# A change to a kernel

A Trainium2 kernel in raw Bass. Each change is traced through the code before it is run; then its result is given, and at the end why.

## The inputs

From the reference program:

~~~python
D_MODEL = 1024
BATCH = 1
SEQ = 512
DEPTH = 1
HEAD_DIM = 64
ATTN_HEADS = 8
ATTN_WIDTH = ATTN_HEADS * HEAD_DIM
ROPE_DIM = HEAD_DIM // 4
ROPE_THETA = 500000.0
DILATED_PATTERNS = ((128, 1), (512, 4), (2048, 16))
HG_HEADS = 4
HG_EXPAND = 128
HG_VDIM = 128
HG_KDIM = HG_HEADS * HG_EXPAND
HG_WIDTH = HG_HEADS * HG_VDIM
HG_CHUNK = 64
MIX_WIDTH = ATTN_WIDTH + HG_WIDTH
IN_SIZES = (ATTN_WIDTH, ATTN_WIDTH, ATTN_WIDTH, HG_KDIM, HG_KDIM, HG_WIDTH, HG_WIDTH)
IN_COLS = sum(IN_SIZES)
D_FF = 2816
EPS = 1e-6
NEG_INF = -1e30
DEPTH_2 = 2
N_HEADS = 8
N_KV = 2
HPG = N_HEADS // N_KV
ATTN_W = N_HEADS * HEAD_DIM
KV_W = N_KV * HEAD_DIM
CONV_CH = D_MODEL - ATTN_W
CONV_W = 3
D_MIX = ATTN_W + CONV_CH
CMP_BLOCK = 32
CMP_STRIDE = 16
CMP_HIDDEN = 256
SEL_BLOCK = 64
SEL_TOPN = 16
WINDOW = 512
WIN_QBLOCK = 128
SEL_QCHUNK = 64
N_EXPERTS = 8
TOP_K = 2
D_FF_EXPERT = 1408
N_DENSE = (DEPTH_2 + 1) // 2
N_MOE = DEPTH_2 // 2
ALPHA = (2 * DEPTH_2) ** 0.25
LN_EPS = 1e-5
def setup_inputs(seed=0):
    out = dict(first_inputs(seed))
    for name, value in second_inputs(seed + 1).items():
        if name != "x":
            out[name + "_2"] = value
    return out
def setup_inputs(seed=0):
    import zlib
    import numpy as np
    out = dict(_drawn_inputs(seed))
    spreads = {}
    factors = {'ffn1_norm': 3.188,
     'q_norm': 8.0,
     'k_norm': 8.0,
     'hg_out_norm': 4.497,
     'ffn2_norm': 5.525,
     'cmp_pos_2': 5.023,
     'cmp_b1_2': 8.0,
     'cmp_b2_2': 8.0}
    for name, (base, spread) in spreads.items():
        noise = np.random.default_rng([zlib.crc32(name.encode()), seed]).standard_normal(out[name].shape)
        drawn = base * np.exp(spread * noise) if base else spread * noise
        out[name] = jnp.asarray(drawn.astype(out[name].dtype))
    for name, factor in factors.items():
        out[name] = (out[name] * factor).astype(out[name].dtype)
    return out
~~~

## The kernel

This version passes the check below. Parts that the changes do not touch are left out, as marked.

~~~python
from contextlib import ExitStack
import numpy as np
import concourse.bass as bass
from concourse import mybir
F32 = mybir.dt.float32
F32R = mybir.dt.float32r
I32 = mybir.dt.int32
U32 = mybir.dt.uint32
ALU = mybir.AluOpType
ACT = mybir.ActivationFunctionType
AX = mybir.AxisListType
P = 128
S = 512
NT = S // P
D = 1024
KD = D // P
FF = 2816 // P
FF_PARTS = (12, 10)
HD = 64
# ... lines 20 to 22 left out
LN_EPS = 1e-5
# ... lines 24 to 28 left out
ALPHA = 4.0 ** 0.25
NE = 8
FE = 1408 // P
# ... lines 32 to 35 left out
EXTRA = (2 * S - NE) // CAP
# ... lines 37 to 46 left out
RAWS, SPLITS = 6, 3
MTAB = (("iota", WIDE), ("upper", P), ("ones", P), ("iota8", NE), ("fold", NE), ("ids", NT), ("empty", 2), ("stretch", 2),
# ... lines 49 to 56 stand in the diff
             ("hg_out_norm", 1), ("lb_logits", 8), ("ln_in_g", 8), ("ln_in_b", 8)]
    for l in range(2):
        names += [(f"ln1_g{l}", 8), (f"ln1_b{l}", 8), (f"ln2_g{l}", 8), (f"ln2_b{l}", 8),
                  (f"conv{l}", 12), (f"cmp_b1{l}", 4), (f"cmp_b2k{l}", 1)]
    for name, n in names:
        col[name] = (at, n)
# ... lines 63 to 69 stand in the diff
        sizes.extend(item_sizes)
    def ffn(name):
        for part, n in enumerate(FF_PARTS):
            stage(f"{name}_up{part}", [ITEM] * n)
            stage(f"{name}_down{part}", [2 * n * TILE] * 4)
    ffn("ffn1")
    stage("inh", [ITEM] * 6)
    stage("tokh", [ITEM] * 2)
    stage("inq", [ITEM] * 4)
    stage("tokv", [ITEM] * 2)
# ... lines 80 to 100 stand in the diff
        def sem(name):
            return ctx.enter_context(nc.semaphore(name))
        consts = sb("consts", [P, NCONST])
        vecs = sb("vecs", [P, NVEC])
        stack1 = ExitStack()
        xT = sb("xT", [P, KD, S], on=stack1)
        xh = sb("xh", [P, KD, S], F32R, on=stack1)
        xl = sb("xl", [P, KD, S], F32R, on=stack1)
# ... lines 109 to 111 left out
        rstd = sb("rstd", [P, S], on=stack1)
        with ExitStack() as ffn_scope:
            ah = sb("ah", [P, max(FF_PARTS), S], F32R, on=ffn_scope)
            al = sb("al", [P, max(FF_PARTS), S], F32R, on=ffn_scope)
            silu_t = sb("silu_t", [P, 2, S], on=ffn_scope)
            gated = sb("gated", [P, 2, S], on=ffn_scope)
            sq = sb("sq", [P, 4, S], on=ffn_scope)
            ssum = sb("ssum", [P, S], on=ffn_scope)
            scaled = sb("scaled", [P, 2, 2, S], on=ffn_scope)
# ... lines 121 to 171 left out
        with ExitStack() as moe:
# ... lines 173 to 192 left out
            mtab = sb("mtab", [P, sum(w for _, w in MTAB)], on=moe)
# ... lines 194 to 212 left out
        ps = ctx.enter_context(nc.psum_tensor("ps", [P, 8, S], F32))
        ident = consts[:, IDENT:IDENT + P]
        def vec(name):
            at, n = VCOL[name]
            return vecs[:, at:at + n]
        raw_loaded = [sem("raw_loaded0"), sem("raw_loaded1")]
        hi_ready, lo_ready, item_done, evac_done = (sem(n) for n in ("hi_ready", "lo_ready", "item_done", "evac_done"))
        consts_loaded, vecs_loaded, stored = sem("consts_loaded"), sem("vecs_loaded"), sem("stored")
        x_loaded = [sem(f"x_loaded{i}") for i in range(KD)]
        raw_first, hi_first, lo_first = sem("raw_first"), sem("hi_first"), sem("lo_first")
        r_sq, r_sum, r_stat, r_rstd, r_turned, u_ready = (sem(n) for n in (
            "r_sq", "r_sum", "r_stat", "r_rstd", "r_turned", "u_ready"))
# ... lines 225 to 244 stand in the diff
            split_base[s] = at
# ... lines 246 to 249 left out
        def item_loop(eng, n0, count, step, peel_last=False, peel_first=False):
            pairs = count // 2
            lo = 1 if n0 == 0 or peel_first else 0
            hi = pairs - 1 if peel_last else pairs
            for j in range(2 * lo):
                step(n0 + j, (n0 + j) % 2, (n0 + j) // 2, j)
            if hi > lo:
                with eng.Fori(lo, hi) as i:
                    for b in range(2):
                        step(i * 2 + (n0 + b), (n0 + b) % 2, i + (n0 + b) // 2, i * 2 + b)
            for j in range(2 * hi, count):
                step(n0 + j, (n0 + j) % 2, (n0 + j) // 2, j)
# ... lines 262 to 287 left out
        def pe_block1_mixer(pe):
# ... lines 289 to 346 left out
            def dense_tok(n, tt, i):
                k = (i + 4) % KD
                cols, tok = slice(k * 256, (k + 1) * 256), slice(tt * P, (tt + 1) * P)
# ... lines 350 to 541 left out
            def square(c):
                if c >= 2:
                    act.wait_ge(q_normed, c - 1)
                if c % 2 == 0:
                    act.wait_ge(p_evac, c // 2 + 1)
                else:
                    act.wait_ge(evac_done, nq + c // 2 + 1)
                nc.scalar.activation(rnq[:, c % 2], pqk[:, c], ACT.Square).then_inc(q_sq, 1)
# ... lines 550 to 606 left out
            def copy(s):
                c, i = unit1(s)
                if s >= 4:
                    act.wait_ge(b_pv, s // 2 - 1)
                for g in range(2):
                    act.wait_ge(b_turned, 2 * s + g + 1)
                    nc.scalar.copy(pt1[:, (s // 2) % 2, 0:i + 1, g, s % 2],
                                   ps[:, 4 + g, 0:(i + 1) * P].rearrange("p (j q) -> p j q", q=P)).then_inc(b_copied, 1)
# ... lines 615 to 893 left out
        def act_mixer(act, chain, l):
# ... lines 895 to 942 left out
            def copy(s):
                t, i, b, c = unit_of(s)
                if s >= 4:
                    act.wait_ge(b_pv, u0 // 2 + s // 2 - 1)
                for g in range(2):
                    act.wait_ge(b_turned, 2 * (u0 + s) + g + 1)
                    nc.scalar.copy(pt2[:, (s // 2) % 2, 0:i + 1, g, s % 2],
                                   ps[:, 4 + g, 0:(i + 1) * P].rearrange("p (j q) -> p j q", q=P)).then_inc(b_copied, 1)
# ... lines 951 to 980 left out
        def dve_mixer(dve, chain, l):
            na, n0, nb = (first[f"{name}{l + 1}"] for name in ("in", "cmp", "conv"))
            base = split_base[f"mixed{l + 1}"]
# ... lines 984 to 1168 left out
        tables3, rows_stored = sem("tables3"), sem("rows_stored")
# ... lines 1170 to 1178 left out
        NP_AT = PLAN - 1
# ... lines 1180 to 1184 left out
        iota, upper, ones, iota8, fold = (tab[n] for n in ("iota", "upper", "ones", "iota8", "fold"))
# ... lines 1186 to 1196 left out
        def sp_moe(sp):
# ... lines 1198 to 1218 left out
            last = sp.value_load(plan[0:1, 1, NP_AT:NP_AT + 1], min_val=NE - 1, max_val=NE + EXTRA - 1)
            for n in range(2):
                sp.wait_ge(e_done, last * NI + (NI + n - RAWS + 1))
                sp.sem_inc(e_raw[n], 16)
            sp.wait_ge(e_scatter, passes * 32)
# ... lines 1224 to 1227 left out
            for tt in range(NT):
                sp.wait_ge(f_row, tt + 1)
# ... lines 1230 to 1237 stand in the diff
                                        bass.IndirectOffsetOnAxis(ap=gidx[0:TAIL, 1:2], axis=0)).then_inc(e_gather, 16)
# ... lines 1239 to 1256 left out
        def pe_moe(pe):
# ... lines 1258 to 1264 stand in the diff
                tt, kh = b // 2, b % 2
# ... lines 1266 to 1308 left out
            with pe.Fori(0, passes) as p:
# ... lines 1310 to 1348 left out
                def down(n):
                    first_c = 2 * (n - UPS)
                    chunks = range(first_c, min(first_c + 2, FE))
# ... lines 1352 to 1392 left out
        def act_moe(act, chain):
# ... lines 1394 to 1399 left out
            def split(p, n, ahead=0):
# ... lines 1401 to 1451 left out
        def dve_moe(dve, chain):
# ... lines 1453 to 1527 left out
            def split(p, n, ahead=0):
# ... lines 1529 to 1612 left out
        def _(sp):
# ... lines 1614 to 1616 left out
            def load_items(n0, count, size, source):
                def step(n, slot, half, j):
                    if not (isinstance(n, int) and n < 2):
                        sp.wait_ge(lo_ready, n - 1)
                    at = source[j] if isinstance(j, int) else source[bass.ds(j, 1)].rearrange("o p c -> (o p) c")
                    if not (isinstance(n, int) and n == 0):
                        sp.dma_start(raw[:, slot, 0:size], at).then_inc(raw_loaded[slot], 16)
# ... lines 1624 to 1634 left out
            load_items(first["tokv"], 2, ITEM, t["tokv"])
# ... lines 1636 to 1642 stand in the diff
                load_items(first[f"conv{l + 1}"], 6, ITEM, t[f"in{l + 1}"][4:10])
# ... lines 1644 to 1657 stand in the diff
                nc.scalar.wait_ge(item_done, n - 1)
            nc.scalar.copy(wh[:, slot, 0:size], raw[:, slot, 0:size]).then_inc(hi_ready, 1)
        def dve_split(n, slot, half, size):
            nc.vector.wait_ge(hi_ready, n + 1)
            nc.vector.tensor_tensor(wl[:, slot, 0:size], raw[:, slot, 0:size], wh[:, slot, 0:size].bitcast(F32),
                                    ALU.subtract).then_inc(lo_ready, 1)
        def ahead(split, n, slot, half, size, j, count):
            if isinstance(j, int) and j == count - 1:
                if n + 1 == len(sizes):
                    return
                size = sizes[n + 1]
            split(n + 1, 1 - slot, half + slot, size)
# ... lines 1670 to 1672 left out
            def then(self, ins):
                self.n += 1
                ins.then_inc(self.s, 1)
                self.eng.wait_ge(self.s, self.n)
        @block.gpsimd
        def _(pool):
            def sum_squares(name):
                at = 8 * RMS[name]
                pool.wait_ge(r_sq, at + 1)
                nc.gpsimd.tensor_copy(ssum[:], sq[:, 0]).then_inc(r_sum, 1)
                for c in range(1, KD):
                    pool.wait_ge(r_sq, at + c + 1)
                    pool.wait_ge(r_sum, at + c)
                    nc.gpsimd.tensor_tensor(ssum[:], ssum[:], sq[:, c % 4], ALU.add).then_inc(r_sum, 1)
# ... lines 1687 to 1689 left out
            pool.wait_ge(x_lo, split_base["mix"] + KD)
            pool.wait_ge(r_rstd, 2)
# ... lines 1692 to 1705 stand in the diff
            act.dma_start(vecs[:], t["vecs"]).then_inc(vecs_loaded, 16)
            for c in range(KD):
                act.dma_start(xT[:, c], t["xT"][:, c]).then_inc(x_loaded[c], 16)
            act.dma_start(consts[:], t["consts"]).then_inc(consts_loaded, 16)
            def rms_hi(name, c):
                nc.scalar.activation(xh[:, c], xT[:, c], ACT.Copy, scale=vec(RMS_GAIN[name])[:, c:c + 1]).then_inc(x_hi, 1)
            def rms_square(name, c):
                at = 8 * RMS[name]
                if c >= 4:
                    act.wait_ge(r_sum, at + c - 3)
                elif at:
                    act.wait_ge(r_sum, at)
                nc.scalar.activation(sq[:, c % 4], xT[:, c], ACT.Square).then_inc(r_sq, 1)
            def rms_rstd(name):
# ... lines 1720 to 1749 stand in the diff
                    def up(n, slot, half, j):
                        ahead(act_split, n, slot, half, ITEM, j, count)
# ... lines 1752 to 1762 left out
                        else:
                            act.wait_ge(evac_done, n + 1)
                        dst = ah[:, j] if isinstance(j, int) else ah[:, bass.ds(j, 1)].rearrange("p o s -> p (o s)")
                        nc.scalar.copy(dst, gated[:, slot]).then_inc(hidden_hi, 1)
                    item_loop(act, n0, count, up, peel_last=True, peel_first=part == 0)
                    size = 2 * count * TILE
                    def down(n, slot, half, j):
                        ahead(act_split, n, slot, half, size, j, 4)
                        if part and after:
                            act.wait_ge(evac_done, n + 1)
# ... lines 1773 to 1787 stand in the diff
                for c in range(4 * part, 4 * part + 4):
                    act.wait_ge(x_loaded[c], 16)
                    rms_hi("ffn1", c)
                    if c % 4 == 0:
                        act.wait_ge(raw_loaded[0] if part else raw_first, 16)
                        nc.scalar.copy(by_part(wh[:, 0, 0:ITEM], part), by_part(raw[:, 0, 0:ITEM], part)).then_inc(
# ... lines 1794 to 1806 left out
            for j in range(4):
# ... lines 1808 to 1810 left out
                act.wait_ge(evac_done, n + 1)
                for c in (2 * j, 2 * j + 1):
# ... lines 1813 to 1836 stand in the diff
            def rms_lo(name, c):
# ... lines 1838 to 1854 stand in the diff
                    if split and k >= 1:
# ... lines 1856 to 1862 stand in the diff
                    def up(n, slot, half, j):
                        ahead(dve_split, n, slot, half, ITEM, j, count)
                        u = j + u0
                        if name in RMS:
                            if isinstance(j, int) and j == 0 and part == 0:
                                dve.wait_ge(r_rstd, RMS[name] + 1)
                            dve.wait_ge(item_done, n + 1)
                            nc.vector.tensor_tensor(scaled[:, slot, 0], ps[:, 4 * slot], rstd[:], ALU.mult).then_inc(u_ready, 1)
                            nc.vector.tensor_tensor(scaled[:, slot, 1], ps[:, 4 * slot + 1], rstd[:], ALU.mult).then_inc(evac_done, 1)
# ... lines 1872 to 1876 left out
                        else:
# ... lines 1878 to 1880 left out
                            nc.vector.tensor_tensor(gated[:, slot], silu_t[:, slot], ps[:, 4 * slot + 1],
                                                    ALU.mult).then_inc(evac_done, 1)
# ... lines 1883 to 1887 left out
                        nc.vector.tensor_tensor(lo, gated[:, slot], hi.bitcast(F32),
                                                ALU.subtract).then_inc(hidden_lo, 1)
                    item_loop(dve, n0, count, up, peel_last=True, peel_first=part == 0)
# ... lines 1891 to 1905 stand in the diff
                dve.wait_ge(item_done, n + 1)
                x2 = xT[:, 2 * j:2 * j + 2] if isinstance(j, int) else xT[:, bass.ds(j * 2, 2)]
                x2 = x2.rearrange("p c s -> p (c s)")
                new2 = ps[:, 4 * slot:4 * slot + 2].rearrange("p c s -> p (c s)")
                if old == 1.0:
                    ins = nc.vector.scalar_tensor_tensor(x2, new2, new, x2, ALU.mult, ALU.add)
                else:
# ... lines 1913 to 1921 stand in the diff
                    rms_lo("ffn1", c)
                    if c % 4 == 0:
                        dve.wait_ge(hi_ready if part else hi_first, 1)
                        nc.vector.tensor_tensor(by_part(wl[:, 0, 0:ITEM], part), by_part(raw[:, 0, 0:ITEM], part),
                                                by_part(wh[:, 0, 0:ITEM].bitcast(F32), part), ALU.subtract).then_inc(
                                                    lo_ready if part else lo_first, 1)
            ffn("ffn1", 0, 1.0, 0.5, "mix")
            for j in range(8):
# ... lines 1930 to 1945 left out
                else:
                    nc.vector.tensor_tensor(itok[:, j - 6], ps[:, 4 * slot:4 * slot + 2].rearrange("p a (b c) -> p (a b) c", b=2),
                                            rtok[:].unsqueeze(2).to_broadcast([P, NT, 256]), ALU.mult).then_inc(evac_done, 1)
            dve_block1_mixer(dve, chain)
            for j in range(4):
                n = first["outa"] + j
                if j:
                    dve_split(n + 1, (n + 1) % 2, (n + 1) // 2, sizes[n + 1])
# ... lines 1954 to 1976 stand in the diff
                nc.tensor.matmul(dst, hi_w, hi_x, start=(k == 0), stop=False)
                nc.tensor.matmul(dst, hi_w, lo_x, start=False, stop=False)
                return nc.tensor.matmul(dst, lo_w, hi_x, start=False, stop=(k == last_k))
            def wait_item(n):
# ... lines 1981 to 2001 stand in the diff
                    if not (eager and stage == "ffn1_up0"):
                        wait_item(n)
                    for i, k in enumerate(order) if eager else ():
                        if stage == "ffn1_up0" and k % 4 == 0:
                            pe.wait_ge(lo_ready if k else lo_first, 1)
                        pe.wait_ge(ready, base + i + 1)
                        for m in range(2):
# ... lines 2009 to 2015 stand in the diff
                                               hi_x[:, k], lo_x[:, k], k, chunks - 1)
# ... lines 2017 to 2032 stand in the diff
                            pe.wait_ge(o_lo, NT * l)
                        hi_x, lo_x = (xh[:, k], xl[:, k]) if k >= 4 else (qh[:, k], ql[:, k])
# ... lines 2035 to 2041 stand in the diff
                for tt in range(NT):
                    if width == 256:
                        dst = ps[:, 4 * slot + tt // 2, (tt % 2) * 256:(tt % 2) * 256 + 256]
                    else:
                        dst = ps[:, 4 * slot + tt, 0:width]
                    tok = slice(tt * P, (tt + 1) * P)
                    for k in range(KD):
                        cols = slice(k * width, (k + 1) * width)
                        nc.tensor.matmul(dst, xh[:, k, tok], wh[:, slot, cols], start=(k == 0), stop=False)
# ... lines 2051 to 2061 stand in the diff
            pe.wait_ge(r_rstd, 2)
            for tt in range(NT):
                mm = nc.tensor.transpose(ps[:, 2, tt * P:(tt + 1) * P], rstd[:, tt * P:(tt + 1) * P], ident)
            mm.then_inc(r_turned, 1)
# ... lines 2066 to 2092 stand in the diff
def column_layout(w):
    k, m = w.shape
# ... lines 2095 to 2099 left out
def expert_layout(wg, wu, wd):
# ... lines 2101 to 2104 left out
        both = np.concatenate([wg[:, :, cols], wu[:, :, cols]], axis=2)
        width = both.shape[2]
        both = both.reshape(NE, 2, 4, P, width).transpose(0, 1, 3, 2, 4)
        w[:, 2 * grp:2 * grp + 2, :, 0:4 * width] = both.reshape(NE, 2, P, 4 * width)
    order = [[starts[2 * j + b] + HD * g + c for b in range(2) for c in range(HD)] for j in range(3) for g in range(4 if j < 2 else 3)]
# ... lines 2110 to 2113 left out
def shape_constants():
    p = np.arange(P)[:, None]
    q = np.arange(P)[None, :]
# ... lines 2117 to 2122 stand in the diff
    partner = np.where(d < half, q + half, q - half)
    consts[:, ROT:ROT + P] = (p == partner) & (d < 2 * half)
    consts[:, HMASK:HMASK + P] = ((p // CHUNK == q // CHUNK) & (p <= q)).astype(np.int32).view(np.float32)
    dist = (np.arange(S)[None, :] * -1 + (S - P) + p)
    count = (dist <= 128) * 1 + (dist % 4 == 0) * 1 + (dist % 16 == 0) * 1
    count = np.where(dist >= 0, count, 0)
# ... lines 2129 to 2142 left out
    tok = np.arange(NT)[None, :, None] * P + p[:, :, None]
    seen = 16 * np.arange(NCMP)[None, None, :] + 31 <= tok
# ... lines 2145 to 2151 stand in the diff
    t = {"xT": np.ascontiguousarray(x.T.reshape(KD, P, S).transpose(1, 0, 2))}
    c = shape_constants()
# ... lines 2154 to 2173 left out
    t["tokh"] = token_layout(w[:, 2560:3072], 256)
    t["inq"] = column_layout(np.concatenate([w[:, 512 * a + P * c:512 * a + P * c + P] for c in range(4) for a in range(2)], axis=1))
# ... lines 2176 to 2187 stand in the diff
        put(f"cmp_b1{l}", cols(i["cmp_b1_2"][l]))
# ... lines 2189 to 2206 left out
        t[f"cmpw{l}"] = small
# ... lines 2208 to 2215 stand in the diff
    router = np.zeros((P, KD, 32), np.float32)
# ... lines 2217 to 2224 left out
    return t
# ... lines 2226 to 2237 stand in the diff
~~~

## The check

Each version is built for the chip and then run in the instruction-level simulator with its race detector on. The run must end, and the outputs must be finite and agree with the reference within bounds. A version can fail by a data race, a semaphore race, a deadlock, NaN or inf, wrong values, a read of memory that it has not written, or a refusal by the build. The simulator fills memory that was never written with NaN and refuses most reads of bytes that still belong to an earlier tile.

## Change 1, to the kernel above

~~~diff
--- before.py
+++ after.py
@@ -49,8 +49,8 @@
         ("shift", 2), ("router", KD * 32))
 SLOT = 24 * TILE
 ITEM = 16 * TILE
-IDENT, ONES_D, ONES_H, ROT, HMASK = (P * i for i in range(5))
-NCONST = 5 * P
+IDENT, ONES_D, ONES_H, ROT, HMASK, LESS_D = (P * i for i in range(6))
+NCONST = 6 * P
 def vector_columns():
     at, col = 0, {}
     names = [("ffn1_norm", 8), ("mix_norm", 8), ("ffn2_norm", 8), ("q_norm", 1), ("k_norm", 1),
@@ -63,7 +63,7 @@
         at += n
     return col, at
 VCOL, NVEC = vector_columns()
-def stream_plan(stop):
+def stream_plan():
     sizes, first = [], {}
     def stage(name, item_sizes):
         first[name] = len(sizes)
@@ -80,21 +80,17 @@
     stage("outh", [ITEM // 2] * 4)
     stage("outa", [ITEM // 2] * 4)
     ffn("ffn2")
-    if stop != "block1":
-        for l in (1, 2):
-            stage(f"in{l}", [ITEM] * 4)
-            stage(f"tok{l}", [KD * 280])
-            stage(f"cmp{l}", [ITEM] * 4)
-            stage(f"conv{l}", [ITEM] * 6)
-            stage(f"out{l}", [ITEM] * 4)
-            if l == 1:
-                ffn("ffn3")
-                if stop == "layer1":
-                    break
+    for l in (1, 2):
+        stage(f"in{l}", [ITEM] * 4)
+        stage(f"tok{l}", [KD * 280])
+        stage(f"cmp{l}", [ITEM] * 4)
+        stage(f"conv{l}", [ITEM] * 6)
+        stage(f"out{l}", [ITEM] * 4)
+        if l == 1:
+            ffn("ffn3")
     return sizes, first
-def build(nc, t, out, stop="all"):
-    sizes, first = stream_plan(stop)
-    full = stop == "all"
+def build(nc, t, out):
+    sizes, first = stream_plan()
     with ExitStack() as ctx:
         def sb(name, shape, dt=F32, on=ctx):
             return on.enter_context(nc.sbuf_tensor(name, shape, dt))
@@ -225,20 +221,16 @@
         silu_ready, gated_ready, hidden_hi, hidden_lo = (sem(n) for n in ("silu_ready", "gated_ready", "hidden_hi", "hidden_lo"))
         x_hi, x_lo = sem("x_hi"), sem("x_lo")
         act_chain, dve_chain = sem("act_chain"), sem("dve_chain")
-        n_sq, n_stat, n_rstd, n_out, n_mean, n_ctr, n_bias = (sem(n) for n in (
-            "n_sq", "n_stat", "n_rstd", "n_out", "n_mean", "n_ctr", "n_bias"))
-        norm_index = {}
-        norms = []
+        n_sum, n_sq, n_stat, n_rstd, n_out, n_mean, n_ctr, n_bias = (sem(n) for n in (
+            "n_sum", "n_sq", "n_stat", "n_rstd", "n_out", "n_mean", "n_ctr", "n_bias"))
         RMS = {"ffn1": 0, "mix": 1, "ffn2": 2}
         RMS_GAIN = {"ffn1": "ffn1_norm", "mix": "mix_norm", "ffn2": "ffn2_norm"}
-        if stop != "block1":
-            norms += [("ln_in", "ln", "ln_in_g", "ln_in_b"), ("ln1_0", "ln", "ln1_g0", "ln1_b0"),
-                      ("ln2_0", "ln", "ln2_g0", "ln2_b0")]
-        if full:
-            norms += [("ln1_1", "ln", "ln1_g1", "ln1_b1")]
-        for i, (name, kind, g, b) in enumerate(norms):
-            ln_before = sum(1 for x in norms[:i] if x[1] == "ln")
-            norm_index[name] = (i, ln_before, kind, g, b)
+        LN = {"ln_in": 0, "ln1_0": 1, "ln2_0": 2, "ln1_1": 3}
+        LN_AFFINE = {"ln_in": ("ln_in_g", "ln_in_b"), "ln1_0": ("ln1_g0", "ln1_b0"), "ln2_0": ("ln2_g0", "ln2_b0"),
+                     "ln1_1": ("ln1_g1", "ln1_b1")}
+        LN_SUMS, LN_SQUARES = 10, 9
+        squares_of = [sq[:, c] for c in range(4)] + [scaled[:, c // 2, c % 2] for c in range(4)]
+        part_sum, part_square, mean_square = ssum, gated[:, 0], gated[:, 1]
         splits = ["ffn1", "mix", "mixed0", "ffn2", "ln_in", "mixed1", "ln1_0", "ln2_0", "mixed2", "tok"]
         split_base, at = {}, 0
         for s in splits:
@@ -1230,8 +1222,6 @@
                 sp.dma_start(out[tt * P:(tt + 1) * P], xtok[:, tt]).then_inc(stored, 16)
             sp.wait_ge(stored, 16 * NT)
         def pool_moe(pool):
-            pool.wait_ge(n_bias, KD)
-            pool.dma_start(mtab[:], t["mtab"]).then_inc(tables3, 16)
             def gather():
                 pool.indirect_dma_start(xrow[:], None, rows_dram, bass.IndirectOffsetOnAxis(ap=gidx[:, 0:1], axis=0)).then_inc(e_gather, 16)
                 pool.indirect_dma_start(xrow_t[:], None, rows_dram,
@@ -1258,7 +1248,7 @@
             pe.wait_ge(tables3, 16)
             for k in range(KD):
                 g = k % 4
-                pe.wait_ge(n_bias, k + 1)
+                pe.wait_ge(n_bias, KD * LN["ln1_1"] + k + 1)
                 mm = nc.tensor.matmul(ps[32 * g:32 * g + 32, 4], router[:, k], xT[:, k], start=(k < 4), stop=(k >= 4))
             mm.then_inc(m_logits, 1)
             def turn_rows(b):
@@ -1636,7 +1626,7 @@
             load_items(first["outh"], 4, ITEM // 2, t["outh"])
             load_items(first["outa"], 4, ITEM // 2, t["outa"])
             load_ffn("ffn2")
-            for l in range(0 if stop == "block1" else 1 if stop == "layer1" else 2):
+            for l in range(2):
                 load_items(first[f"in{l + 1}"], 4, ITEM, t[f"in{l + 1}"][0:4])
                 load_items(first[f"tok{l + 1}"], 1, KD * 280, t[f"tok{l + 1}"])
                 load_items(first[f"cmp{l + 1}"], 4, ITEM, t[f"cmp{l + 1}"])
@@ -1644,14 +1634,7 @@
                 load_items(first[f"out{l + 1}"], 4, ITEM, t[f"out{l + 1}"])
                 if l == 0:
                     load_ffn("ffn3")
-            if full:
-                sp_moe(sp)
-            if not full:
-                sp.wait_ge(evac_done, len(sizes))
-                if stop == "layer1":
-                    sp.wait_ge(x_lo, split_base["ln2_0"] + KD)
-                sp.dma_start(out, xT[:]).then_inc(stored, 16)
-                sp.wait_ge(stored, 16)
+            sp_moe(sp)
         def act_split(n, slot, half, size):
             nc.scalar.wait_ge(raw_loaded[slot], (half + 1) * 16)
             if not (isinstance(n, int) and n < 2):
@@ -1692,14 +1675,45 @@
             pool.dma_start(mask1[:], t["mask1"]).then_inc(tables1, 16)
             pool.dma_start(rope[:], t["rope"]).then_inc(tables1, 16)
             pool.dma_start(reset[:], t["reset"]).then_inc(tables1, 16)
-            sum_squares("ffn2")
-            for l, norm_name in enumerate(("ln_in", "ln2_0")[:0 if stop == "block1" else 1 if stop == "layer1" else 2]):
-                pool.wait_ge(x_lo, split_base[norm_name] + KD)
+            def norm_sums(name, n):
+                i = LN[name]
+                for c in range(6):
+                    pool.wait_ge(evac_done, n - 2 + c // 2)
+                    if c == 0:
+                        ins = nc.gpsimd.tensor_copy(part_sum[:], xT[:, 0])
+                    else:
+                        pool.wait_ge(n_sum, LN_SUMS * i + c)
+                        ins = nc.gpsimd.tensor_tensor(part_sum[:], part_sum[:], xT[:, c], ALU.add)
+                    ins.then_inc(n_sum, 1)
+                for c in range(4):
+                    pool.wait_ge(n_sq, LN_SQUARES * i + c + 1)
+                    if c == 0:
+                        ins = nc.gpsimd.tensor_copy(part_square, squares_of[0])
+                    else:
+                        pool.wait_ge(n_sum, LN_SUMS * i + 6 + c)
+                        ins = nc.gpsimd.tensor_tensor(part_square, part_square, squares_of[c], ALU.add)
+                    ins.then_inc(n_sum, 1)
+            def norm_bias(name):
+                for c in range(KD):
+                    pool.wait_ge(x_lo, split_base[name] + c + 1)
+                    nc.gpsimd.tensor_scalar(xT[:, c], xT[:, c], vec(LN_AFFINE[name][1])[:, c:c + 1], None, ALU.add).then_inc(n_bias, 1)
+            def mixer_tables(l):
                 pool.dma_start(mask2[:], t["mask2"]).then_inc(tables2, 16)
                 pool.dma_start(cmask[:], t["cmask"]).then_inc(tables2, 16)
                 pool.dma_start(cmpw[:], t[f"cmpw{l}"]).then_inc(tables2, 16)
-            if full:
-                pool_moe(pool)
+            sum_squares("ffn2")
+            for l, name in enumerate(("ln_in", "ln2_0")):
+                norm_sums(name, first[f"ffn{l + 2}_down1"] + 3)
+                pool.wait_ge(x_lo, split_base[name] + KD)
+                mixer_tables(l)
+                norm_bias(name)
+                if l:
+                    pool.wait_ge(evac_done, first["out2"] + 1)
+                    pool.dma_start(mtab[:], t["mtab"]).then_inc(tables3, 16)
+                norm_sums(f"ln1_{l}", first[f"out{l + 1}"] + 3)
+                if l == 0:
+                    norm_bias("ln1_0")
+            pool_moe(pool)
         @block.scalar
         def _(act):
             chain = Chain(act, act_chain)
@@ -1720,30 +1734,29 @@
                 act.wait_ge(r_stat, RMS[name] + 1)
                 chain.then(nc.scalar.activation(rstd[:], ps[:, 2], ACT.Ln, bias=EPS))
                 nc.scalar.activation(rstd[:], rstd[:], ACT.Exp, scale=-0.5).then_inc(r_rstd, 1)
-            def norm_stats(name):
-                i, lns, kind, _, _ = norm_index[name]
+            def norm_stats(name, n):
+                i = LN[name]
                 act.preload_act_table_set(LN_EXP)
+                for c in range(KD):
+                    if c < 6:
+                        act.wait_ge(n_ctr, 2 * KD * i + c + 1)
+                    else:
+                        act.wait_ge(evac_done, n + 1)
+                    nc.scalar.activation(squares_of[c], xT[:, c], ACT.Square).then_inc(n_sq, 1)
+                act.wait_ge(n_mean, 2 * i + 2)
+                nc.scalar.activation(mean_square, ps[:, 3], ACT.Square, scale=float(KD) ** 0.5).then_inc(n_sq, 1)
+                act.wait_ge(n_stat, i + 1)
+                chain.then(nc.scalar.activation(rstd[:], ps[:, 6], ACT.Ln, bias=LN_EPS))
+                nc.scalar.activation(rstd[:], rstd[:], ACT.Exp, scale=-0.5).then_inc(n_rstd, 1)
+            def norm_hi(name):
+                i, b = LN[name], vec(LN_AFFINE[name][1])
                 for k in range(KD):
-                    if i == 0 and k == 0:
-                        act.wait_ge(r_sum, 8 * len(RMS))
-                    if kind == "ln":
-                        act.wait_ge(n_ctr, 8 * lns + k + 1)
-                    if k >= 4 or i > 0:
-                        act.wait_ge(n_stat, 8 * i + k - 3)
-                    nc.scalar.activation(sq[:, k % 4], xT[:, k], ACT.Square).then_inc(n_sq, 1)
-                act.wait_ge(n_stat, 8 * (i + 1))
-                chain.then(nc.scalar.activation(rstd[:], ps[:, 0], ACT.Ln, bias=LN_EPS))
-                nc.scalar.activation(rstd[:], rstd[:], ACT.Exp, scale=-0.5).then_inc(n_rstd, 1)
-            def norm_hi(name, base):
-                i, lns, kind, _, b = norm_index[name]
-                for k in range(KD):
-                    act.wait_ge(n_out, 8 * i + k + 1)
-                    if name not in split_base:
-                        nc.scalar.activation(xT[:, k], xT[:, k], ACT.Identity, bias=vec(b)[:, k:k + 1]).then_inc(n_bias, 1)
-                        continue
-                    chain.then(nc.scalar.activation(xT[:, k], xT[:, k], ACT.Identity, bias=vec(b)[:, k:k + 1]))
-                    nc.scalar.copy(xh[:, k], xT[:, k]).then_inc(x_hi, 1)
-            def ffn(name, ups, after=None):
+                    act.wait_ge(n_out, KD * i + k + 1)
+                    if name in split_base:
+                        nc.scalar.activation(xh[:, k], xT[:, k], ACT.Identity, bias=b[:, k:k + 1]).then_inc(x_hi, 1)
+                    else:
+                        nc.scalar.activation(xT[:, k], xT[:, k], ACT.Identity, bias=b[:, k:k + 1]).then_inc(n_bias, 1)
+            def ffn(name, ups, after=None, norm=None):
                 for part, count in enumerate(FF_PARTS):
                     n0 = first[f"{name}_up{part}"]
                     u0 = ups + (FF_PARTS[0] if part else 0)
@@ -1773,15 +1786,21 @@
                             for c in (2 * j, 2 * j + 1):
                                 rms_hi(after, c)
                                 rms_square(after, c)
-                    if part and after:
+                    if part:
                         for j in range(4):
                             n = first[f"{name}_down{part}"] + j
                             down(n, n % 2, n // 2, j)
+                        if norm:
+                            norm_stats(norm, n)
+                            norm_hi(norm)
                     else:
                         item_loop(act, first[f"{name}_down{part}"], 4, down, peel_last=True)
-            def plain_items(stage, count):
-                item_loop(act, first[stage], count,
-                          lambda n, slot, half, j: ahead(act_split, n, slot, half, ITEM, j, count), peel_last=True)
+            def out_items(l, norm):
+                for j in range(4):
+                    n = first[f"out{l}"] + j
+                    ahead(act_split, n, n % 2, n // 2, ITEM, j, 4)
+                norm_stats(norm, n)
+                norm_hi(norm)
             act.preload_act_table_set(LN_EXP)
             act.wait_ge(vecs_loaded, 16)
             for part in range(2):
@@ -1813,24 +1832,13 @@
                     rms_square("ffn2", c)
             for c in range(KD):
                 rms_hi("ffn2", c)
-            ffn("ffn2", FF)
-            def post_norm(name, done):
-                act.wait_ge(evac_done, done)
-                norm_stats(name)
-                norm_hi(name, split_base.get(name))
-            if stop == "block1":
-                return
-            post_norm("ln_in", first["in1"])
+            ffn("ffn2", FF, norm="ln_in")
             act_mixer(act, chain, 0)
-            plain_items("out1", 4)
-            post_norm("ln1_0", first["ffn3_up0"])
-            ffn("ffn3", 2 * FF)
-            post_norm("ln2_0", first.get("in2", len(sizes)))
-            if full:
-                act_mixer(act, chain, 1)
-                plain_items("out2", 4)
-                post_norm("ln1_1", len(sizes))
-                act_moe(act, chain)
+            out_items(1, "ln1_0")
+            ffn("ffn3", 2 * FF, norm="ln2_0")
+            act_mixer(act, chain, 1)
+            out_items(2, "ln1_1")
+            act_moe(act, chain)
         @block.vector
         def _(dve):
             chain = Chain(dve, dve_chain)
@@ -1838,17 +1846,27 @@
                 dve.wait_ge(x_hi, split_base[name] + c + 1)
                 nc.vector.scalar_tensor_tensor(xl[:, c], xT[:, c], vec(RMS_GAIN[name])[:, c:c + 1], xh[:, c].bitcast(F32),
                                                ALU.mult, ALU.subtract).then_inc(x_lo, 1)
-            def norm(name, base, split=True):
-                i, lns, kind, g, _ = norm_index[name]
-                if kind == "ln":
-                    dve.wait_ge(n_mean, lns + 1)
-                    for k in range(KD):
-                        nc.vector.tensor_tensor(xT[:, k], xT[:, k], ps[:, 1], ALU.subtract).then_inc(n_ctr, 1)
-                    dve.wait_ge(n_ctr, 8 * (lns + 1))
+            def norm_shift(name, old):
+                i = LN[name]
+                dve.wait_ge(n_mean, 2 * i + 1)
+                for c in range(KD):
+                    by = -float(KD) / 6.0 / (1.0 if c < 6 else old)
+                    nc.vector.scalar_tensor_tensor(xT[:, c], ps[:, 2], by, xT[:, c], ALU.mult, ALU.add).then_inc(n_ctr, 1)
+                dve.wait_ge(n_ctr, 2 * KD * i + KD)
+            def norm(name, n):
+                i, (g, b) = LN[name], LN_AFFINE[name]
+                dve.wait_ge(evac_done, n + 1)
+                dve.wait_ge(n_sq, LN_SQUARES * i + KD)
+                dve.wait_ge(n_mean, 2 * i + 2)
+                for k in range(KD):
+                    nc.vector.tensor_tensor(xT[:, k], xT[:, k], ps[:, 3], ALU.subtract).then_inc(n_ctr, 1)
+                dve.wait_ge(n_ctr, 2 * KD * (i + 1))
                 dve.wait_ge(n_rstd, i + 1)
                 def low(k):
-                    dve.wait_ge(x_hi, base + k + 1)
-                    nc.vector.tensor_tensor(xl[:, k], xT[:, k], xh[:, k].bitcast(F32), ALU.subtract).then_inc(x_lo, 1)
+                    dve.wait_ge(x_hi, split_base[name] + k + 1)
+                    nc.vector.scalar_tensor_tensor(xl[:, k], xT[:, k], vec(b)[:, k:k + 1], xh[:, k].bitcast(F32), ALU.add,
+                                                   ALU.subtract).then_inc(x_lo, 1)
+                split = name in split_base
                 for k in range(KD):
                     nc.vector.scalar_tensor_tensor(xT[:, k], xT[:, k], vec(g)[:, k:k + 1], rstd[:], ALU.mult,
                                                    ALU.mult).then_inc(n_out, 1)
@@ -1856,7 +1874,7 @@
                         low(k - 1)
                 if split:
                     low(KD - 1)
-            def ffn(name, ups, old, new, after=None):
+            def ffn(name, ups, old, new, after=None, norm_name=None):
                 for part, count in enumerate(FF_PARTS):
                     n0 = first[f"{name}_up{part}"]
                     u0 = ups + (FF_PARTS[0] if part else 0)
@@ -1891,15 +1909,21 @@
                     size = 2 * count * TILE
                     def down(n, slot, half, j):
                         ahead(dve_split, n, slot, half, size, j, 4)
+                        if part and norm_name and j == 3:
+                            norm_shift(norm_name, 1.0)
+                        if part == 0 and name == "ffn3":
+                            dve.wait_ge(n_bias, KD * 2)
                         add_to_x(n, slot, j, old if part == 0 else 1.0, new)
                         if part and after:
                             dve.wait_ge(evac_done, n + 1)
                             for c in (2 * j, 2 * j + 1):
                                 rms_lo(after, c)
-                    if part and after:
+                    if part:
                         for j in range(4):
                             n = first[f"{name}_down{part}"] + j
                             down(n, n % 2, n // 2, j)
+                        if norm_name:
+                            norm(norm_name, n)
                     else:
                         item_loop(dve, first[f"{name}_down{part}"], 4, down, peel_last=True)
             def add_to_x(n, slot, j, old, new):
@@ -1913,9 +1937,16 @@
                     assert new == 1.0
                     ins = nc.vector.scalar_tensor_tensor(x2, x2, old, new2, ALU.mult, ALU.add)
                 ins.then_inc(evac_done, 1)
-            def out_items(stage, old):
-                item_loop(dve, first[stage], 4, lambda n, slot, half, j: (
-                    ahead(dve_split, n, slot, half, ITEM, j, 4), add_to_x(n, slot, j, old, 1.0)), peel_last=True)
+            def out_items(l, norm_name):
+                for j in range(4):
+                    n = first[f"out{l}"] + j
+                    ahead(dve_split, n, n % 2, n // 2, ITEM, j, 4)
+                    if j == 0:
+                        dve.wait_ge(n_bias, KD * (2 * l - 1))
+                    if j == 3:
+                        norm_shift(norm_name, ALPHA)
+                    add_to_x(n, n % 2, j, ALPHA, 1.0)
+                norm(norm_name, n)
             dve.wait_ge(vecs_loaded, 16)
             for part in range(2):
                 for c in range(4 * part, 4 * part + 4):
@@ -1954,23 +1985,13 @@
                 add_to_x(n, n % 2, j, 1.0, 1.0)
             for c in range(KD):
                 rms_lo("ffn2", c)
-            ffn("ffn2", FF, 1.0, 0.5)
-            def post_norm(name, done):
-                dve.wait_ge(evac_done, done)
-                norm(name, split_base.get(name), name in split_base)
-            if stop == "block1":
-                return
-            post_norm("ln_in", first["in1"])
+            ffn("ffn2", FF, 1.0, 0.5, norm_name="ln_in")
             dve_mixer(dve, chain, 0)
-            out_items("out1", ALPHA)
-            post_norm("ln1_0", first["ffn3_up0"])
-            ffn("ffn3", 2 * FF, ALPHA, 1.0)
-            post_norm("ln2_0", first.get("in2", len(sizes)))
-            if full:
-                dve_mixer(dve, chain, 1)
-                out_items("out2", ALPHA)
-                post_norm("ln1_1", len(sizes))
-                dve_moe(dve, chain)
+            out_items(1, "ln1_0")
+            ffn("ffn3", 2 * FF, ALPHA, 1.0, norm_name="ln2_0")
+            dve_mixer(dve, chain, 1)
+            out_items(2, "ln1_1")
+            dve_moe(dve, chain)
         @block.tensor
         def _(pe):
             def split_product(dst, hi_w, lo_w, hi_x, lo_x, k, last_k):
@@ -1981,21 +2002,30 @@
                 pe.wait_ge(lo_ready, n + 1)
                 if not (isinstance(n, int) and n < 2):
                     pe.wait_ge(evac_done, n - 1)
-            def norm(name):
-                i, lns, kind, _, _ = norm_index[name]
-                if kind == "ln":
-                    for k in range(KD):
-                        mm = nc.tensor.matmul(ps[:, 1], consts[:, ONES_D:ONES_D + P], xT[:, k], start=(k == 0), stop=(k == KD - 1))
-                    mm.then_inc(n_mean, 1)
-                for k in range(KD):
-                    pe.wait_ge(n_sq, 8 * i + k + 1)
-                    nc.tensor.matmul(ps[:, 0], consts[:, ONES_D:ONES_D + P], sq[:, k % 4], start=(k == 0),
-                                     stop=(k == KD - 1)).then_inc(n_stat, 1)
+            def norm_middle(name):
+                pe.wait_ge(n_sum, LN_SUMS * LN[name] + 6)
+                nc.tensor.matmul(ps[:, 2], consts[:, ONES_D:ONES_D + P], part_sum[:], start=True, stop=True).then_inc(n_mean, 1)
+            def norm_end(name, n):
+                i, ones = LN[name], consts[:, ONES_D:ONES_D + P]
+                def square(c):
+                    pe.wait_ge(n_sq, LN_SQUARES * i + c + 1)
+                    nc.tensor.matmul(ps[:, 6], ones, squares_of[c], start=(c == 4), stop=False)
+                square(4)
+                square(5)
+                pe.wait_ge(evac_done, n + 1)
+                nc.tensor.matmul(ps[:, 3], ones, xT[:, 6], start=True, stop=False)
+                nc.tensor.matmul(ps[:, 3], ones, xT[:, 7], start=False, stop=True).then_inc(n_mean, 1)
+                pe.wait_ge(n_sum, LN_SUMS * (i + 1))
+                nc.tensor.matmul(ps[:, 6], ones, part_square, start=False, stop=False)
+                square(6)
+                square(7)
+                pe.wait_ge(n_sq, LN_SQUARES * (i + 1))
+                nc.tensor.matmul(ps[:, 6], consts[:, LESS_D:LESS_D + P], mean_square, start=False, stop=True).then_inc(n_stat, 1)
             def rms_stat(name):
                 pe.wait_ge(r_sum, 8 * RMS[name] + 8)
                 pe.wait_ge(consts_loaded, 16)
                 nc.tensor.matmul(ps[:, 2], consts[:, ONES_D:ONES_D + P], ssum[:], start=True, stop=True).then_inc(r_stat, 1)
-            def columns(stage, count, chunks, hi_x, lo_x, ready, base, order=None, rms=None):
+            def columns(stage, count, chunks, hi_x, lo_x, ready, base, order=None, rms=None, norm=None):
                 order = order or range(chunks)
                 def step(n, slot, half, j):
                     eager = isinstance(j, int) and j == 0
@@ -2009,7 +2039,10 @@
                             tile = slice((m * chunks + k) * TILE, (m * chunks + k + 1) * TILE)
                             mm = split_product(ps[:, 4 * slot + m], wh[:, slot, tile], wl[:, slot, tile],
                                                hi_x[:, k], lo_x[:, k], i, chunks - 1)
+                    last = isinstance(j, int) and j == count - 1
                     for m in range(2) if not eager else ():
+                        if m and last and norm:
+                            norm_middle(norm)
                         for k in range(chunks):
                             tile = slice((m * chunks + k) * TILE, (m * chunks + k + 1) * TILE)
                             mm = split_product(ps[:, 4 * slot + m], wh[:, slot, tile], wl[:, slot, tile],
@@ -2017,16 +2050,20 @@
                     mm.then_inc(item_done, 1)
                     if eager and rms:
                         rms_stat(rms)
+                    if last and norm:
+                        norm_end(norm, n)
                 item_loop(pe, first[stage], count, step, peel_first=True)
-            def mixed_columns(l):
+            def mixed_columns(l, norm):
                 def step(n, slot, half, j):
                     wait_item(n)
-                    eager = isinstance(j, int) and j == 0
+                    eager = j == 0
                     if not eager:
                         order = [(m, i, k) for m in range(2) for i, k in enumerate(MIXED_ORDER)]
                     else:
                         order = [(m, i, k) for i, k in enumerate(MIXED_ORDER) for m in range(2)]
                     for m, i, k in order:
+                        if j == 3 and (m, i) == (1, 0):
+                            norm_middle(norm)
                         if eager and m == 0 and k >= 4:
                             pe.wait_ge(x_lo, split_base[f"mixed{l}"] + i + 1)
                         if eager and m == 0 and k == 0:
@@ -2035,7 +2072,11 @@
                         tile = slice((m * KD + k) * TILE, (m * KD + k + 1) * TILE)
                         mm = split_product(ps[:, 4 * slot + m], wh[:, slot, tile], wl[:, slot, tile], hi_x, lo_x, i, KD - 1)
                     mm.then_inc(item_done, 1)
-                item_loop(pe, first[f"out{l}"], 4, step, peel_first=True)
+                    if j == 3:
+                        norm_end(norm, n)
+                for j in range(4):
+                    n = first[f"out{l}"] + j
+                    step(n, n % 2, n // 2, j)
             def tokens(n, width):
                 slot = n % 2
                 wait_item(n)
@@ -2051,11 +2092,11 @@
                         nc.tensor.matmul(dst, xh[:, k, tok], wl[:, slot, cols], start=False, stop=False)
                         mm = nc.tensor.matmul(dst, xl[:, k, tok], wh[:, slot, cols], start=False, stop=(k == KD - 1))
                 mm.then_inc(item_done, 1)
-            def ffn(name, split, ups):
+            def ffn(name, split, ups, norm=None):
                 for part, count in enumerate(FF_PARTS):
                     columns(f"{name}_up{part}", count, KD, xh, xl, x_lo, split_base[split],
                             rms=name if name in RMS and part == 0 else None)
-                    columns(f"{name}_down{part}", 4, count, ah, al, hidden_lo, ups)
+                    columns(f"{name}_down{part}", 4, count, ah, al, hidden_lo, ups, norm=norm if part else None)
                     ups += count
             ffn("ffn1", "ffn1", 0)
             columns("inh", 6, KD, xh, xl, x_lo, split_base["mix"], rms="mix")
@@ -2066,27 +2107,17 @@
             for j in range(2):
                 tokens(first["tokh"] + j, 256)
             pe_block1_mixer(pe)
-            ffn("ffn2", "ffn2", FF)
-            def post_norm(name, done):
-                pe.wait_ge(evac_done, done)
-                norm(name)
-            if stop == "block1":
-                return
-            post_norm("ln_in", first["in1"])
+            ffn("ffn2", "ffn2", FF, "ln_in")
             columns("in1", 4, KD, xh, xl, x_lo, split_base["ln_in"])
             tokens(first["tok1"], 280)
             pe_mixer(pe, 0)
-            mixed_columns(1)
-            post_norm("ln1_0", first["ffn3_up0"])
-            ffn("ffn3", "ln1_0", 2 * FF)
-            post_norm("ln2_0", first.get("in2", len(sizes)))
-            if full:
-                columns("in2", 4, KD, xh, xl, x_lo, split_base["ln2_0"])
-                tokens(first["tok2"], 280)
-                pe_mixer(pe, 1)
-                mixed_columns(2)
-                post_norm("ln1_1", len(sizes))
-                pe_moe(pe)
+            mixed_columns(1, "ln1_0")
+            ffn("ffn3", "ln1_0", 2 * FF, "ln2_0")
+            columns("in2", 4, KD, xh, xl, x_lo, split_base["ln2_0"])
+            tokens(first["tok2"], 280)
+            pe_mixer(pe, 1)
+            mixed_columns(2, "ln1_1")
+            pe_moe(pe)
 def up_layout(w1, w3):
     a = np.stack([w1, w3]).reshape(2, KD, P, -1, P)
     return np.ascontiguousarray(a.transpose(3, 2, 0, 1, 4)).reshape(a.shape[3], P, ITEM)
@@ -2117,6 +2148,7 @@
     consts = np.zeros((P, NCONST), np.float32)
     consts[:, IDENT:IDENT + P] = p == q
     consts[:, ONES_D:ONES_D + P] = 1.0 / D
+    consts[:, LESS_D:LESS_D + P] = -1.0 / D
     consts[:, ONES_H:ONES_H + P] = (p // HD == q // HD) / HD
     half = HD // 8
     d = q % HD
@@ -2145,7 +2177,7 @@
     seen = np.concatenate([seen, np.zeros((P, NT, 1), bool)], axis=2)
     cmask = np.stack([np.where(seen, 0.0, NEG), seen], axis=1).reshape(P, 2, NT * NPAD).astype(np.float32)
     return {"cmask": cmask, "consts": consts, "mask1": mask1, "mask2": mask2, "rope": rope, "reset": reset}
-def lay_out(i, stop):
+def lay_out(i):
     def cols(w):
         return w.reshape(-1, P).T
     x = np.asarray(i["x"]).reshape(S, D)
@@ -2176,12 +2208,10 @@
     t["tokv"] = token_layout(w[:, 1024:1536], 256)
     t["outh"] = column_layout(i["w_out"][0][512:])
     t["outa"] = column_layout(i["w_out"][0][:512])
-    if stop == "block1":
-        return t
     put("ln_in_g", cols(i["ln_in_g_2"]))
     put("ln_in_b", cols(i["ln_in_b_2"]))
     t["mask2"], t["cmask"] = c["mask2"], c["cmask"]
-    for l in range(2 if stop == "all" else 1):
+    for l in range(2):
         for name in ("ln1_g", "ln1_b", "ln2_g", "ln2_b"):
             put(f"{name}{l}", cols(i[f"{name}_2"][l]))
         put(f"conv{l}", cols(i["conv_w_2"][l]))
@@ -2208,8 +2238,6 @@
     t["ffn3_up"] = up_layout(i["ffn_wg_2"][0], i["ffn_wu_2"][0])
     t["ffn3_down0"] = column_layout(i["ffn_wd_2"][0][:cut])
     t["ffn3_down1"] = column_layout(i["ffn_wd_2"][0][cut:])
-    if stop != "all":
-        return t
     q, tok = np.arange(P), np.arange(P)[:, None] + P * np.arange(NT)[None, :]
     empty = np.stack([2 * S + q, 2 * S + P + q % 32], axis=1)
     stretch = np.stack([q * 0 + 1, q * 0 + 4], axis=1)
@@ -2226,12 +2254,11 @@
 def kernel(**inputs):
     import concourse.bacc as bacc
     from concourse.bass_utils import run_bass_kernel_spmd
-    t = lay_out({k: np.asarray(v) for k, v in inputs.items()}, STOP)
+    t = lay_out({k: np.asarray(v) for k, v in inputs.items()})
     nc = bacc.Bacc("TRN2", target_bir_lowering=False, num_devices=1)
     aps = {k: nc.dram_tensor(f"in_{k}", a.shape, mybir.dt.from_np(a.dtype), kind="ExternalInput").ap() for k, a in t.items()}
-    shape = (S, D) if STOP == "all" else (P, KD, S)
+    shape = (S, D)
     out = nc.dram_tensor("out", shape, F32, kind="ExternalOutput").ap()
-    build(nc, aps, out, STOP)
+    build(nc, aps, out)
     got = run_bass_kernel_spmd(nc, [{f"in_{k}": a for k, a in t.items()}], core_ids=[0]).results[0]["out"]
-    return got.reshape(1, S, D) if STOP == "all" else got
-STOP = "all"
+    return got.reshape(1, S, D)
~~~

### Trace

1. The diff, hunk by hunk.
 - Constants: `LESS_D` is added and `NCONST` becomes 6*P, so `consts` grows 512 bytes per partition.
 - Plan and build: `stop` and `full` disappear. Stages in1 to out2 and ffn3 are always present.
 - Semaphores: `n_sum` is new. `LN` indices are 0 to 3. `squares_of` names four `sq` slots and four `scaled` slots. `part_sum` is `ssum`; `part_square` and `mean_square` are `gated` slots.
 - MoE: the `mtab` DMA moves, and the `n_bias` wait gets an offset of 24.
 - SP: both stop paths go.
 - Pool: `norm_sums`, `norm_bias` and `mixer_tables` are new.
 - ACT: `norm_stats` and `norm_hi` are rewritten, and the items of `ffn2_down1`, `ffn3_down1` and the out stages now all go through plain Python loops.
 - DVE: `norm_shift` is new and `norm` is rewritten. New `n_bias` waits guard xT.
 - PE: `norm_middle` writes bank 2 and `norm_end` writes banks 3 and 6. `columns` gets `norm` and `last`; `mixed_columns` becomes a Python loop over j.
 - Host: the `LESS_D` values are added and the `stop` code is removed.

2. Arithmetic of the new norm. `ps[:, 2]` holds the sum of chunks 0 to 5 divided by 1024. The factor `-float(KD) / 6.0` is -8/6, which gives the sum over 768, the mean of those six chunks. For chunks 6 and 7 of an out stage the factor is divided by `old`, because `add_to_x` later multiplies by ALPHA. After the shift, chunks 0 to 5 sum to zero, so `ps[:, 3]` from xT 6 and 7 alone is the remaining mean m. `mean_square` is `scale=float(KD) ** 0.5` squared, 8 m*m. Over 128 partitions times -1/1024 that is -m*m. The variance is right.

3. Pool counts for ln_in, i = 0. `norm_sums` waits `evac_done` at n-2, n-1 and n, where n is the last down item. Item n-3 evacuated means n-2, so chunks 0 and 1 are final, and so on. `n_sum` reaches 6, then 10. The waits `LN_SUMS * i + c` and `LN_SUMS * i + 6 + c` cover each read of the Pool's own previous result. `n_sum` for i = 1 starts at 10, which agrees with `LN_SUMS * (i + 1)`.

4. `n_bias` counts. Pool gives 8 (ln_in), 16 (ln1_0), 24 (ln2_0); ACT gives 32 (ln1_1). DVE waits `KD * (2 * l - 1)`: 8 for out1 and 24 for out2. ffn3 waits 16. `pe_moe` waits 25 to 32. Could ACT's increments meet the wait for 24? They need `n_out` of ln1_1, which DVE issues after that wait, so no.

5. Reads of xT against Pool's in-place bias. `low(k)` reads xT and increments `x_lo` on completion. ACT's read comes before that through `x_hi`. Pool waits `x_lo` at `split_base[name] + c + 1`. This closes.

6. PSUM bank 3. ACT's `mean_square` waits `n_mean` at 2i+2 and reads `ps[:, 3]`. DVE's `norm` waits `n_sq` at `LN_SQUARES * i + KD`, which is 8 and not 9, and `n_mean` at 2i+2, then also reads `ps[:, 3]`. Nothing orders the two reads. The Trainium skill's page on PSUM says ScalarE and VectorE reading one bank and quadrant at once raise a collision, reads against reads included. This is a possible conflict, provided that execution reaches the line.

7. Does execution reach it? `norm_shift("ln_in", 1.0)` waits `n_mean` at 1 before the evacuation of ffn2's last down item. The only increments of `n_mean` printed are in `norm_middle` and `norm_end`. For ffn2 these are called from `columns`, through `norm=norm if part else None`, under
 `last = isinstance(j, int) and j == count - 1`.
 So j must be a Python integer on item 3.

8. The loop in `columns` is `item_loop(pe, first[stage], count, step, peel_first=True)`, a context line that the change leaves alone. `peel_last` keeps its default False. By hand for `ffn2_down1`, count = 4:
 - `pairs` = 2; `lo` = 1 because `peel_first` is set; `hi` = 2.
 - the first Python loop runs j = 0 and 1.
 - `hi > lo` holds, so `eng.Fori(1, 2)` is emitted and `step` is traced with j = `i * 2 + 0` and `i * 2 + 1`, values of the loop register.
 - the last Python loop is `range(4, 4)`, empty.
 Item 3 is therefore traced with j = `i * 2 + 1`, which is not an int. `last` is False for it, and False for j = 0 and 1 because neither equals 3. Neither `norm_middle` nor `norm_end` is emitted.

9. Could another route supply them? `mixed_columns` calls `norm_middle` and `norm_end` in a plain loop `for j in range(4)`, but it comes after `columns("in1", ...)`, `tokens` and `pe_mixer` on PE. `columns("in1", ...)` waits `x_lo` at `split_base["ln_in"]` and above, which DVE gives only after `norm_shift`. The ACT and DVE sides use plain loops for part 1, so both do expect the norm: `if part and norm_name and j == 3: norm_shift(norm_name, 1.0)` is traced with j = 3 as an int. Might `Fori(1, 2)` hand back an integer for its single trip? The printed code treats `i` as a register value (`bass.ds(j, 1)` where j is not an int), and nothing printed unrolls it.

10. The stall in order. PE finishes item n and increments `item_done`. Pool reaches `n_sum` = 6. DVE does its `ahead` split and waits `n_mean >= 1`, which stays 0. `evac_done` for item n never comes. ACT waits `n_ctr >= 1` in `norm_stats`. Pool waits `n_sq >= 1`. PE waits `x_lo` for in1. SP stops behind `lo_ready`. All five stand still.

11. Remaining places. `qh` and `ql` are read by PE during out items while Pool writes `ssum` and ACT writes `sq` and `scaled`. Whether those bytes overlap, and whether `mtab` overlaps any, depends on left-out allocations. Both lie after the stall. Earlier work is little touched: ffn1 is untouched, and in the Python-unrolled items of `ffn2_down1` slot `n % 2` and half `n // 2` agree with `item_loop`'s values. The dropped `r_sum` wait before `sq` is reused is covered, since `rms_rstd("ffn2")` waits `r_stat`, which PE gives after `r_sum` 24.

12. Weighing. The missing `norm_middle` and `norm_end` are certain on every schedule and are met at the first LayerNorm, at the end of ffn2. The unordered bank 3 reads would come later. The forecast is a hang: VectorE waits for an `n_mean` increment that no emitted matmul gives. The remaining doubt is whether a one-trip `Fori` yields an integer.

Verdict before the run: it deadlocks (chance of passing: 8 in 100).

### Result

The version failed with a data race.

~~~text
PsumBankConflict: PSUM bank conflict (core 0): Activation READ(ps) and the earlier DVE READ(ps) both use PSUM bank 3, partitions 0-31, and nothing orders them: the earlier instruction is DVE instruction #595 and engine Activation is only synchronized with DVE instructions through #587.
Prior Instruction I-4571 : DVE TensorTensor out=[dt.float32@xT_set+3584:[[4096, 128], [1, 512]]] in=[dt.float32@xT_set+3584:[[4096, 128], [1, 512]], dt.float32@ps_set+1536:[[4096, 128], [1, 512]]] op=AluOpType.subtract  update:S[n_ctr]++1
Current Instruction I-2176 : ACT Activation wait:S[n_mean]>=2 out=[dt.float32@gated_set+512:[[1024, 128], [1, 512]]] in=[dt.float32@ps_set+1536:[[4096, 128], [1, 512]], 0, 2.8284271247461903, 0] func=ActivationFunctionType.Square  update:S[n_sq]++1
  Fi
~~~

## Trying a fix

Step 6 found this fault: Activation's bank 3 read is `mean_square` (I-2176, `n_mean>=2`), DVE's #595 the chunk 7 subtract in `norm`, and ordering stops at #587. A repair must make DVE await the ninth `n_sq`. `norm` serves all four LayerNorms of the `LN` table, so one line suffices.

~~~diff
--- before.py
+++ after.py
@@ -1857,5 +1857,5 @@
                 i, (g, b) = LN[name], LN_AFFINE[name]
                 dve.wait_ge(evac_done, n + 1)
-                dve.wait_ge(n_sq, LN_SQUARES * i + KD)
+                dve.wait_ge(n_sq, LN_SQUARES * (i + 1))
                 dve.wait_ge(n_mean, 2 * i + 2)
                 for k in range(KD):
~~~

The ninth `n_sq` comes from the ScalarE read of bank 3, so every DVE subtract follows it. That read needs only `n_mean` at 2i+2, which TensorE gives after the last evacuation, so no cycle of waits arises. The next norm's squares need `n_ctr` from later DVE work, so the count stays sound. The remaining risk is a hidden second fault in left-out allocations, such as `qh` or `mtab` overlapping scratch; a pass is still more likely. Chance of passing: 82 in 100.

The patched version passed the check.

The pass confirms that the patch cures the fault, though the patched version was not run on a chip. It gives up only the overlap of the ScalarE read with the subtracts. "A repair must make DVE await the ninth `n_sq`" is too strong: a wait in `norm_stats` for `n_ctr` at `2 * KD * (i + 1)` before `mean_square` would order the pair the other way, without a cycle.

## Why change 1 failed

The Trainium skill's page on PSUM gives the rule: two engines in one bank and quadrant at once collide, reads against reads included. It reports wrong data and an error status for colliding readers, so a chip is exposed whenever these two overlap (not run). Before the change only DVE read the mean, in `ps[:, 1]`, while ScalarE read `ps[:, 0]`, another bank.

The trace in hindsight. Step 6 found the exact pair and the count of 8 against 9, but left it as "possible". Steps 7 to 10 put a hang ahead of it, and step 12 called the missing `norm_middle` and `norm_end` certain on every schedule, though it kept a doubt about the one-trip `Fori`.

Steps 8 and 9 are where it went wrong: step 8 concluded that neither call is emitted, and step 9 supported that with "nothing printed unrolls it". Both assumed that `with eng.Fori(lo, hi)` gives a register value even for the single trip `Fori(1, 2)`, which is builder behaviour that the printed code does not settle. The run reached instructions that wait for `n_mean` at 2, so both calls were emitted for `ln_in`. Likely the one-trip loop yields an integer j = 3. The stall chain of step 10 falls with it, and so does step 11's "Both lie after the stall".

The printed code did decide the other question: `LN_SUMS, LN_SQUARES = 10, 9`, and a DVE wait for the eighth `n_sq` increment. The conflict needed no unseen line. The patched version passes with `columns` and `item_loop` as they stood in the failing version, so the run bears out that no hang comes from them.

To carry over. When a change gives a second engine a read of a PSUM bank, check that the waits order its read after the other engine's access or before it, directly or through a chain, since two reads of one bank and quadrant collide as well. Here the increment that completes the ScalarE read is the ninth of the group, so a wait for the eighth does not order it. A fault that the printed counts prove should outrank one that depends on how the builder treats a one-trip loop.
